# Two-layer modulated network with mLSTM and 31-tap convolution branches

A Trainium2 kernel in Tile, and a series of changes to it. Each change is traced through the code, then its result is given.

For each of two layers the kernel normalises and modulates the features, then runs a convolution branch in `u` and an mLSTM branch over four heads. It merges both under gates and adds the gated result to the residual. Dense products split weights and activations into high and low F32R parts and sum three matmuls per block in PSUM. ScalarE and VectorE evacuate those sums, while GpSimd takes some of the subtractions and state scaling. The 31-tap convolution is cut into small VectorE tasks in `filler`, which `fill` places between dense blocks. Tile derives all semaphores from tile accesses, and the pool tags decide which tiles share slots; `tc.issue_after` adds edges that keep chosen work behind a given instruction of its engine.

## The inputs

The reference program's inputs, by name, type and shape:

~~~text
x_prompt: float32 [1, 512, 1024]
x_sample: float32 [8, 1, 1024]
c_prompt: float32 [1, 1024]
c_sample: float32 [8, 1024]
state_mlstm_C: float32 [2, 8, 4, 256, 256]
state_mlstm_n: float32 [2, 8, 4, 256]
state_mlstm_m: float32 [2, 8, 4]
state_mlstm_conv: float32 [2, 8, 3, 1024]
state_conv: float32 [2, 8, 30, 1024]
w_ada: float32 [2, 1024, 3072]
b_ada: float32 [2, 3072]
norm_w: float32 [2, 1024]
w_in: float32 [2, 1024, 7168]
mconv_w: float32 [2, 4, 1024]
mconv_b: float32 [2, 1024]
w_q: float32 [2, 4, 256, 256]
w_k: float32 [2, 4, 256, 256]
w_v: float32 [2, 4, 256, 256]
w_gate: float32 [2, 3072, 8]
b_gate: float32 [2, 8]
gn_w: float32 [2, 1024]
skip: float32 [2, 1024]
w_br_m: float32 [2, 1024, 1024]
cconv_w: float32 [2, 31, 1024]
cconv_b: float32 [2, 1024]
cln_w: float32 [2, 1024]
cln_b: float32 [2, 1024]
w_br_c: float32 [2, 1024, 1024]
w_out: float32 [2, 1024, 1024]
final_norm_w: float32 [1024]
~~~

## The kernel

This version passes the check below. Parts that the changes do not touch are left out, as marked.

~~~python
from contextlib import ExitStack
import numpy as np
import concourse.bacc as bacc
import concourse.bass as bass
import concourse.tile as tile
from concourse import mybir
from concourse.bass_utils import run_bass_kernel_spmd
from concourse.masks import make_identity
F32 = mybir.dt.float32
F32R = mybir.dt.float32r
I32 = mybir.dt.int32
AF = mybir.ActivationFunctionType
ALU = mybir.AluOpType
AX = mybir.AxisListType
PSUM = bass.MemoryType.PSUM
DRAM = bass.MemoryType.DRAM
L = 2
D = 1024
KT = D // 128
TP = 512
TS = 8
T = TP + TS
HT = T // 2
QT = T // 4
ET = T // 8
H = 4
DH = 256
# ... lines 28 to 32 left out
EPS = 1e-6
NEG = -1e30
NPAIR = 40
RAWB = 2
S8B = 3
WB = 3
T5B = 4
KO = 6
M_SPLIT = 4
F_V = 10
F_QK = 8
F_H = 0
F_GM = 7
F_Z = 7
F_ZL = 0
O_BADA = 0
O_NORM = 24
O_WG = 0
O_MCB = O_WG + 192
O_GN = O_MCB + 8
O_SKIP = O_GN + 8
O_CCB = O_SKIP + 8
O_CLW = O_CCB + 8
O_CLB = O_CLW + 8
O_MCW = O_CLB + 8
O_CCW = O_MCW + KT * W4
NV = O_CCW + KT * W31
PR_GAB = 0
PR_XM = 8
PR_ZM = 12
PR_GMB = 16
PR_ZC = 24
PR_GC = 28
PR_BRC = 32
PR_OUT = 36
def build(nc, tc, ctx, ap):
    def pool(name, bufs=1, **kw):
        return ctx.enter_context(tc.tile_pool(name=name, bufs=bufs, **kw))
# ... lines 71 to 79 left out
    ident = const.tile([128, 128], F32, name="ident")
    make_identity(nc, ident)
    sel32 = const.tile([128, 32], F32, name="sel32")
    selt = tmp.tile([128, 32], F32, tag="t520", bufs=T5B, name="selt")
# ... lines 84 to 86 left out
    unused = const.tile([128, 1], F32, name="unused")
    v.tensor_reduce(out=unused, in_=sel32[:, 0:S0], op=ALU.add, axis=AX.X)
    ones = const.tile([128, 128], F32, name="ones")
    v.memset(ones, 1.0)
    selg = const.tile([128, 128], F32, name="selg")
# ... lines 92 to 96 left out
    selr = const.tile([128, 16], F32R, name="selr")
# ... lines 98 to 100 left out
    identr = const.tile([128, 128], F32R, name="identr")
    s.copy(identr, ident)
    mneg0 = tmp.tile([128, 128], F32, tag="t520", bufs=T5B, name="mneg0")
# ... lines 104 to 106 left out
    mneg = const.tile([128, 128], F32R, name="mneg")
    s.copy(mneg, mneg0)
    mk = const.tile([16, 4], F32, name="mk")
    g.memset(mk, 1.0)
    g.affine_select(out=mk, in_=mk, pattern=[[4, 4]], compare_op=ALU.is_gt, fill=0.0, base=4, channel_multiplier=-1)
    fnw = const.tile([128, KT], F32, name="fnw")
    nc.sync.dma_start(fnw, ap["fnw"])
    zq = const.tile([128, KT * TS * TS + 32], F32, name="zq")
    v.memset(zq, 0.0)
    ur = const.tile([128, TP], F32R, name="ur")
    v.memset(ur.bitcast(F32), 0.0)
    vtok = const.tile([128, V1], F32, name="vtok")
    v.memset(vtok, 1.0)
    def pm(name, tag="m", bufs=3):
        return psp.tile([128, 512], F32, tag=tag, bufs=bufs, name=name)
    HALF = (slice(0, HT), slice(HT, T))
    class Pairs:
        def __init__(self, tag, dt, name):
            self.tiles = [big.tile([128, 2, T], dt, tag=f"{tag}{i}", name=name) for i in range(KT // 2)]
        def __getitem__(self, ix):
            _, k, c = ix
            return self.tiles[k // 2][:, k % 2, c]
        def tail(self, i, n):
            return self.tiles[i][:, :, T - n:T]
    def t520(name):
        return tmp.tile([128, T], F32, tag="t520", bufs=T5B, name=name)
    def rsqrt(vv, shape, tag):
        yi = sml.tile(shape, I32, tag="yi" + tag, bufs=1, name="yi")
        t = sml.tile(shape, F32, tag="yt" + tag, bufs=1, name="yt")
# ... lines 136 to 143 left out
    def split_w(src, n, w=1024, place=(None, None)):
        out = []
        for i in range(n):
            sl = wts.tile([128, w], F32, tag="raw", bufs=RAWB, name="raw")
            nc.sync.dma_start(sl, src[:, i * w:(i + 1) * w])
            if place[i]:
                hi, lo = (a[:, 0:w] for a in place[i])
            else:
                hi = wts.tile([128, w], F32R, tag="whi", bufs=WB, name="whi")
                lo = wts.tile([128, w], F32R, tag="wlo", bufs=WB, name="wlo")
            s.copy(hi, sl)
            g.tensor_tensor(out=lo, in0=sl, in1=hi.bitcast(F32), op=ALU.subtract)
            out.append((hi, lo))
        return out
    def dense(w, xh, xl, nk, evac, halves=(0, 1)):
        hi, lo = w
        for c in halves:
            p = pm("pd", "d")
            n = 0
            for k in range(nk):
                ws = slice(k * 128, (k + 1) * 128)
                for a, b in ((hi, xh), (hi, xl), (lo, xh)):
                    mm = te.matmul(p[:, 0:HT], a[:, ws], b[:, k, HALF[c]], start=(n == 0), stop=(n == 3 * nk - 1))
                    n += 1
            evac(HALF[c], p[:, 0:HT])
        return mm
    def col_sums(acc, src, first, last):
        for j in range(4):
            te.matmul(acc[32 * j:32 * j + 32, 0:QT], ones[:, 0:32], src[:, j * QT:(j + 1) * QT],
                      start=first, stop=last)
# ... lines 174 to 193 left out
    def presum(total, sq, first, cols=slice(0, T)):
        if first:
            g.tensor_copy(total[:, cols], sq[:, cols])
        else:
            g.tensor_tensor(out=total[:, cols], in0=total[:, cols], in1=sq[:, cols], op=ALU.add)
    def rstd_of(acc):
        var = sml.tile([128, QT], F32, tag="var", bufs=1, name="var")
        v.tensor_scalar(out=var, in0=acc[:, 0:QT], scalar1=1.0 / D, scalar2=EPS, op0=ALU.mult, op1=ALU.add)
        return rsqrt(var, [128, QT], "q")
    cT = const.tile([128, KT, 32], F32, name="cT")
    v.memset(cT, 0.0)
    cin = tmp.tile([128, KT, 9], F32, tag="t520", bufs=T5B, name="cin")
    nc.sync.dma_start(cin, ap["cT"])
    s.activation(cT[:, :, 0:9], cin, AF.Silu)
    def dense_pair(w0, w1, xh, xl, evac0, evac1, hook):
# ... lines 209 to 213 left out
        def step(acc, k):
            (hi, lo), c, p, _ = acc
            ws = slice(k * 128, (k + 1) * 128)
            for i, (a, b) in enumerate(((hi, xh), (hi, xl), (lo, xh))):
                te.matmul(p[:, 0:HT], a[:, ws], b[:, k, HALF[c]], start=(k == 0 and i == 0),
                          stop=(k == KT - 1 and i == 2))
        for k in range(KO):
            for acc in accs:
# ... lines 222 to 227 left out
    def ada_start(l):
        avec = sml.tile([128, 32], F32, tag="avec", bufs=2, name="avec")
        nc.sync.dma_start(avec, ap["avec"][l])
        mod = sml.tile([128, 24, 9], F32, tag="mod", bufs=2, name="mod")
        sa = sml.tile([128, KT, 9], F32, tag="sa", bufs=2, name="sa")
        return avec, mod, sa
    def ada_tile(tag):
        if tag in "kv":
            return [big.tile([128, 2, 512], F32, tag=f"{tag}{i}", name="wada") for i in range(4)]
        raw = big.tile([128, 4, 2, 512], F32, tag=tag, name="wada")
        return [raw[:, i] for i in range(4)]
    def ada_half(l, c, raw, kp, eng=nc.sync):
        for i in range(kp, kp + 2):
            eng.dma_start(raw[i], ap["w_ada"][l, c, i])
    def ada_load(l, c, tag):
        raw = ada_tile(tag)
        for kp in range(0, 4, 2):
            ada_half(l, c, raw, kp)
        return raw
    def ada_chunk(l, adas, c, tag, ps=("m", 3)):
        return ada_mul(adas, c, ada_load(l, c, tag), ps)
    def ada_mul(adas, c, raw, ps=("m", 3), stream=False):
        vec, mod, sa = adas
        acc = pm("ada", *ps)
        for n in range(KT):
            k = n if stream else KT - 1 - n
            r = 32 * (k % 4)
            te.matmul(acc[r:r + 32, :], cT[:, k, :], raw[k // 2][:, k % 2, :], start=(n < 4), stop=(n >= 4))
        asb = t520("asb")
        s.copy(asb[:, 0:512], acc)
        def tail():
            pt = pm("adat", *ps)
            ks = slice(c * 4, c * 4 + 4)
            for i in range(4):
                te.matmul(pt[:, i * 9:i * 9 + 9], asb[:, i * 128:(i + 1) * 128], sel32[:, 0:9], start=True, stop=True)
            v.tensor_tensor(out=mod[:, ks, :], in0=pt[:, 0:36].rearrange("p (m r) -> p m r", r=9),
                            in1=vec[:, O_BADA + c * 4:O_BADA + c * 4 + 4].unsqueeze(2).to_broadcast([128, 4, 9]),
                            op=ALU.add)
            if c < 4:
                o = 2 * c
                v.scalar_tensor_tensor(out=sa[:, o:o + 2, :], in0=mod[:, 4 * c:4 * c + 2, :], scalar=1.0,
                                       in1=vec[:, O_NORM + o:O_NORM + o + 2].unsqueeze(2).to_broadcast([128, 2, 9]),
                                       op0=ALU.add, op1=ALU.mult)
        return tail
    def shift_at(k):
        return 4 * (k // 2) + 2 + k % 2
    def pcol(vec, o, k):
        return vec[:, o + k:o + k + 1]
    def split_act(hi, lo, src, eng=None):
        s.copy(hi, src)
        (eng or v).tensor_tensor(out=lo, in0=src, in1=hi.bitcast(F32), op=ALU.subtract)
    def residual(x, xo, mod, m):
        def ev(c, p):
            n = HT if c is HALF[0] else HT - TS
            v.scalar_tensor_tensor(out=x[:, m, c.start:c.start + n], in0=p[:, 0:n], scalar=mod[:, 16 + m, 0:1],
                                   in1=xo[:, c.start:c.start + n], op0=ALU.mult, op1=ALU.add)
            if n < HT:
                ts_ = sml.tile([128, TS], F32, tag="ots", bufs=2, name="ots")
                v.tensor_tensor(out=ts_, in0=p[:, n:HT], in1=mod[:, 16 + m, 1:9], op=ALU.mult)
                ev.last = v.tensor_tensor(out=x[:, m, TP:T], in0=ts_, in1=xo[:, TP:T], op=ALU.add)
        return ev
    def last_out(x, x_src, mod, mh, ml):
        accs = [pm("rmsn"), pm("rmsn")]
        total = s8.tile([128, T], F32, tag="s4", bufs=2, name="total")
        w = {}
        xo = big.tile([128, KT, T], F32, tag="u", name="xo")
        for k in range(0, KT, 2):
            nc.sync.dma_start(xo[:, k:k + 2], x_src[:, k:k + 2])
        def half(m, c):
            ev = residual(x, xo[:, m], mod, m)
            dense(w[m], mh, ml, KT, ev, (c,))
            sq = t520("sqo")
            s.activation(sq[:, HALF[c]], x[:, m, HALF[c]], AF.Square)
            if m < KT - 1:
# ... lines 302 to 309 left out
        def inv_rms(c):
            var = sml.tile([128, ET], F32, tag="var", bufs=1, name="var")
            v.tensor_scalar(out=var, in0=accs[c][:, 0:ET], scalar1=1.0 / D, scalar2=EPS, op0=ALU.mult, op1=ALU.add)
            return rsqrt(var, [128, ET], "q")
        def spread(r):
            p = pm("frb")
            for j in range(4):
                te.matmul(p[:, j * ET:(j + 1) * ET], ident[:, 32 * j:32 * j + 1].to_broadcast([128, 128]), r,
                          start=True, stop=True)
            rbs = t520("rbs")
            s.copy(rbs[:, 0:HT], p[:, 0:HT])
            return p, rbs
        def write(c, p, rbs, order):
            for k0 in order:
                for k in (k0, k0 + 1):
                    if k < 6:
                        v.tensor_tensor(out=x[:, k, HALF[c]], in0=x[:, k, HALF[c]], in1=p[:, 0:HT], op=ALU.mult)
                    else:
                        g.tensor_tensor(out=x[:, k, HALF[c]], in0=x[:, k, HALF[c]], in1=rbs[:, 0:HT], op=ALU.mult)
                nc.sync.dma_start(ap["o_y"][:, k0:k0 + 2, HALF[c]], x[:, k0:k0 + 2, HALF[c]])
        def place(i):
            if KT - M_SPLIT <= i < KT - 2:
                b = i - (KT - M_SPLIT)
                return tuple(big.tile([128, 2, T], F32R, tag=f"k{2 * b + j}", name="wk").rearrange("p a t -> p (a t)")
                             for j in range(2))
# ... lines 335 to 352 left out
    x = big.tile([128, KT, T], F32, tag="xc", name="x")
# ... lines 354 to 358 left out
    for l in range(L):
# ... lines 360 to 364 left out
        if l == 0:
            raws += [ada_load(l, c, "vku"[c - 1]) for c in range(1, 4)]
            def scale_x(ks):
                for k in ks:
                    for c in range(2):
                        v.tensor_tensor(out=x[:, k, HALF[c]], in0=x[:, k, HALF[c]], in1=rb[c], op=ALU.mult)
            scale_x(range(2))
            ada_mul(adas, 0, raws[0], ("d", 3), True)()
        hh = big.tile([128, KT, T], F32R, tag="hh", name="hh")
        hl = big.tile([128, KT, T], F32R, tag="hl", name="hl")
        def norm_in(k):
# ... lines 376 to 390 left out
            if k % 2 == 1:
                ks = slice(k - 1, k + 1)
                hs = sml.tile([128, 2, TS], F32, tag="hs", bufs=2, name="hs")
# ... lines 394 to 401 left out
        def hook(k):
            nonlocal u
            if l == 0 and k % 2 == 1:
                c = (k + 1) // 2
                ada_mul(adas, c, raws[c], stream=True)()
                for i in range(2):
                    norm_in(2 * c + i)
            if k == KO - 1:
                u = big.tile([128, KT, T], F32, tag="u", name="u")
# ... lines 411 to 415 left out
        filler = []
        def fill(n):
            for _ in range(min(n, len(filler))):
                filler.pop(0)()
        vec = sml.tile([128, NV], F32, tag="vec", bufs=1, name="vec")
        nc.sync.dma_start(vec, ap["vec"][l])
        rows = sml.tile([48, 9], F32, tag="rows", bufs=1, name="rows")
        nc.sync.dma_start(rows, ap["rows"][l])
        def conv31_sample(k):
            us = sml.tile([128, W31, TS], F32, tag="us", bufs=1, name="us")
# ... lines 426 to 428 left out
            pr = tmp.tile([128, W31, TS], F32, tag="t520", bufs=T5B, name="upr")
# ... lines 430 to 434 left out
        def conv31_tasks(k):
            acc = []
            def wcol(sft):
                o = O_CCW + k * W31 + W31 - 1 - sft
                return vec[:, o:o + 1]
            def first():
                acc.extend(psp.tile([128, TP], F32, tag="cv", bufs=2, name="cv") for _ in range(2))
                v.tensor_scalar(out=acc[0], in0=u[:, k, 0:TP], scalar1=wcol(0), scalar2=pcol(vec, O_CCB, k),
                                op0=ALU.mult, op1=ALU.add)
            def second():
                v.memset(acc[1][:, 0:2], 0.0)
                v.tensor_scalar(out=acc[1][:, 2:TP], in0=u[:, k, 0:TP - 2], scalar1=wcol(2), scalar2=None,
                                op0=ALU.mult)
            def tap(a, sft):
                v.scalar_tensor_tensor(out=acc[a][:, sft:TP], in0=u[:, k, 0:TP - sft], scalar=wcol(sft),
                                       in1=acc[a][:, sft:TP], op0=ALU.mult, op1=ALU.add)
            def last():
                o = t520("co")
                v.scalar_tensor_tensor(out=o[:, 1:TP], in0=u[:, k, 0:TP - 1], scalar=wcol(1),
                                       in1=acc[1][:, 1:TP], op0=ALU.mult, op1=ALU.add)
                v.tensor_copy(u[:, k, 0:1], acc[0][:, 0:1])
                v.tensor_tensor(out=u[:, k, 1:TP], in0=acc[0][:, 1:TP], in1=o[:, 1:TP], op=ALU.add)
            return [first, second] + [lambda sft=sft: tap(1 - sft % 2, sft) for sft in range(3, W31)] + [last]
        def gab_b(k, raw=False, w=None):
            wb, wa = w or split_w(ap["wst"][l, PR_GAB + k], 2)
            sg = t520("sg")
            def evb(c, p):
                if raw or w:
                    s.copy(sg[:, c], p)
                    if w and c is HALF[1]:
                        s.activation(sg, sg, AF.Sigmoid)
                else:
                    s.activation(sg[:, c], p, AF.Sigmoid)
            def eva(c, p):
                v.tensor_tensor(out=u[:, k, c], in0=p, in1=sg[:, c], op=ALU.mult)
            def gab_a():
                if w:
                    dense_pair(wb, wa, hh, hl, evb, eva, hook)
                    mm = None
                else:
                    mm = dense(wa, hh, hl, KT, eva)
                nc.sync.dma_start(ap["o_conv_p"][l, :, k], u[:, k, TP - W31 + 1:TP])
                conv31_sample(k)
                filler.extend(conv31_tasks(k))
                return mm
            if not w:
                dense(wb, hh, hl, KT, evb)
                if raw:
                    s.activation(sg, sg, AF.Sigmoid)
            return gab_a
        def gab(k, raw=False, w=None):
            return gab_b(k, raw, w)()
        mtail = sml.tile([128, KT, W4 - 1], F32, tag="mtail", name="mtail")
        def proj(w, src, dst, h, sc):
            for m in range(2):
                wm = tuple(a[:, m * 256:(m + 1) * 256] for a in w)
                if sc is None:
                    dense(wm, src[:, 0], src[:, 1], 2, lambda c, p: s.copy(dst[:, 2 * h + m, c], p))
                else:
                    mm = dense(wm, src[:, 0], src[:, 1], 2,
                               lambda c, p: s.activation(dst[:, 2 * h + m, c], p, AF.Copy, scale=sc))
            return mm if sc is not None else None
        def do_xm(h):
            ws = split_w(ap["wst"][l, PR_XM + h], 2)
            xm = s8.tile([128, 2, T], F32, tag="s4", bufs=2, name="xm")
            xms = s8.tile([128, 2, 2, T], F32R, tag="s8", bufs=S8B, name="xms")
            acs = sml.tile([128, 2, TS], F32, tag="acs", bufs=2, name="acs")
            for j in range(2):
                k = 2 * h + j
                def ev(c, p):
                    s.copy(xm[:, j, c], p)
                    s.copy(xms[:, 0, j, c], p)
                dense(ws[j], hh, hl, KT, ev)
                v.tensor_tensor(out=xms[:, 1, j], in0=xm[:, j], in1=xms.bitcast(F32)[:, 0, j], op=ALU.subtract)
                g.tensor_copy(mtail[:, k, :], xm[:, j, TP - W4 + 1:TP])
                cw = O_MCW + k * W4
                ac = pm("ac")
                s.activation(ac, xm[:, j, 0:TP], AF.Copy, scale=vec[:, cw + 3:cw + 4])
                for sft in range(1, W4):
                    v.scalar_tensor_tensor(out=ac[:, sft:TP], in0=xm[:, j, 0:TP - sft],
                                           scalar=vec[:, cw + 3 - sft:cw + 4 - sft], in1=ac[:, sft:TP],
                                           op0=ALU.mult, op1=ALU.add)
                s.activation(xc[:, k, 0:TP], ac, AF.Silu, bias=pcol(vec, O_MCB, k))
            xw = sml.tile([128, 2, W4, TS], F32, tag="xw", bufs=2, name="xw")
            nc.sync.dma_start(xw[:, :, 0:W4 - 1], ap["mconv"][l, h])
            v.tensor_copy(xw[:, :, W4 - 1], xm[:, :, TP:T])
            nc.sync.dma_start(ap["o_mconv_s"][l, h], xw[:, :, 1:W4])
            xp = sml.tile([128, 2, W4, TS], F32, tag="xp", bufs=2, name="xp")
# ... lines 523 to 525 left out
            for j in range(2):
                s.activation(xc[:, 2 * h + j, TP:T], acs[:, j], AF.Silu, bias=pcol(vec, O_MCB, 2 * h + j))
            return xms
        def do_v(h, xms):
            proj(split_w(ap["wqkv"][l, h][:, 1024:1536], 1, 512)[0], xms, vv, h, None)
        def do_qk(h):
            w = split_w(ap["wqkv"][l, h][:, 0:1024], 1)[0]
            xcs = s8.tile([128, 2, 2, T], F32R, tag="s8", bufs=S8B, name="xcs")
            for j in range(2):
                k = 2 * h + j
                s.copy(xcs[:, 0, j], xc[:, k, :])
                v.tensor_tensor(out=xcs[:, 1, j], in0=xc[:, k, :], in1=xcs.bitcast(F32)[:, 0, j], op=ALU.subtract)
                g.tensor_scalar(out=xc[:, k, :], in0=xc[:, k, :], scalar1=pcol(vec, O_SKIP, k), scalar2=1.0,
                                op0=ALU.mult, op1=ALU.mult)
            proj(tuple(a[:, 0:512] for a in w), xcs, q, h, None)
            return proj(tuple(a[:, 512:1024] for a in w), xcs, kk, h, DH ** -0.5)
        gab(0, w=w01)
        if l == 0:
            gtails = [ada_chunk(l, adas, 4, "q"), ada_chunk(l, adas, 5, "v")]
        else:
            gtails.append(ada_mul(adas, *raws.pop(0)))
        for tail in gtails:
            tail()
        xc = big.tile([128, KT, T], F32, tag="xc", name="xc")
        q = big.tile([128, KT, T], F32, tag="q", name="q")
        kk = Pairs("k", F32, "kk")
        vv = Pairs("v", F32, "vv")
        xms = {0: do_xm(0)}
        for h in range(H):
            if h + 1 < H:
                xms[h + 1] = do_xm(h + 1)
            else:
                gab(1)
            fill(F_V)
            do_v(h, xms.pop(h))
            mm = do_qk(h)
            fill(F_QK)
        nc.sync.dma_start(ap["o_mconv_p"][l], mtail)
        gsb = t520("gsb")
        mkx = t520("mkx")
        s.copy(mkx[0:16, 0:TP].rearrange("p (b c) -> p b c", b=4), mk.unsqueeze(2).to_broadcast([16, 4, 128]))
        g4 = s8.tile([48, 4, T], F32, tag="s8", bufs=S8B, name="g4")
        gif, ge, gw, logf = (g4[:, i, :] for i in range(4))
        sxt = s8.tile([128, 2 * T], F32, tag="s4", bufs=2, name="sxt")
# ... lines 570 to 572 left out
        srcs = [(t, 2 * h + j) for h in range(H) for t in (2, 0, 1) for j in range(2)]
        pgs = [pm("pg") for _ in HALF]
        with tc.issue_after(mm.ins):
            for r in range(6):
                for n, c in enumerate(HALF):
                    for j in range(4):
                        t, k = srcs[r * 4 + j]
                        o = O_WG + (t * 8 + k) * 8
                        te.matmul(pgs[n][32 * j:32 * j + 32, 0:HT], vec[:, o:o + 32], (q, kk, vv)[t][:, k, c],
                                  start=(r == 0), stop=(r == 5))
        for n, c in enumerate(HALF):
            s.copy(gsb[:, c], pgs[n][:, 0:HT])
            pf = pm("pf")
            te.matmul(pf[:, 0:HT], selg, gsb[:, c], start=True, stop=True)
# ... lines 587 to 608 left out
        lms = sml.tile([16, TS], F32, name="lms")
        mn = sml.tile([16, TS], F32, name="mn")
# ... lines 611 to 613 left out
        sx = sml.tile([16, 3, TS], F32, name="sx")
# ... lines 615 to 626 left out
        stT = sml.tile([128, 4, 36], F32, name="stT")
        v.tensor_copy(stT, pt.rearrange("p (b r) -> p b r", b=4)[:, :, 0:36])
        en = sml.tile([128, 4, 4], F32, name="en")
# ... lines 630 to 635 left out
        prod = tmp.tile([128, KT, 32], F32, tag="t520", bufs=T5B, name="prod")
# ... lines 637 to 644 left out
        qk = sml.tile([128, 1], F32, name="qk")
        v.tensor_copy(qk, pv_[:, 256:257])
        vsc = dr.tile([TS, H, V1], F32, name="vsc", tag="vsc", bufs=2)
# ... lines 648 to 652 left out
        bc = sml.tile([128, 2, 4, TS], F32, name="bc")
        sp = sml.tile([128, 3], F32, name="sp")
        wsk = sml.tile([128, H, 2, TS], F32, name="wsk")
# ... lines 656 to 667 left out
        qc = sml.tile([128, V1], F32, name="qc")
        def sample(b):
            cb = s8.tile([128, KT, V1], F32, tag="s8", bufs=S8B, name="cb")
            nc.sync.dma_start(cb, ap["C0"][l, b])
            vb = s8.tile([128, H, V1], F32, tag="s4", bufs=2, name="vb")
            nc.sync.dma_start(vb.rearrange("p h c -> p (h c)"),
                              vsc[b].rearrange("h c -> (h c)").partition_broadcast(128))
            p = pm("pqc")
            for j in range(2):
                for h in range(H):
                    k = 2 * h + j
                    o = (k * TS + b) * TS
                    te.matmul(p[32 * h:32 * h + 32, 0:V1], zq[:, o:o + 32], cb[:, k, :],
                              start=(j == 0), stop=(j == 1))
            if b == 0:
                v.tensor_copy(qc, p[:, 0:V1])
            else:
                v.tensor_tensor(out=qc, in0=qc, in1=p[:, 0:V1], op=ALU.add)
            def update():
                for h in range(H):
                    g.tensor_scalar(out=cb[:, 2 * h:2 * h + 2, :], in0=cb[:, 2 * h:2 * h + 2, :],
                                    scalar1=bc[:, 0, h, b:b + 1], scalar2=1.0, op0=ALU.mult, op1=ALU.mult)
                    for j in range(2):
                        v.scalar_tensor_tensor(out=cb[:, 2 * h + j, :], in0=vb[:, h, :], scalar=wsk[:, h, j, b:b + 1],
                                               in1=cb[:, 2 * h + j, :], op0=ALU.mult, op1=ALU.add)
                nc.sync.dma_start(ap["o_C_s"][l, b], cb)
            return update
        NG = 4 * H + 1
        hvs = [q[:, 2 * h:2 * h + 2, :].rearrange("p a c -> p (a c)")[:, 0:4 * V1].rearrange(
            "p (a c) -> p a c", a=4) for h in range(H)]
        mv = sml.tile([128, NG, 2], F32, name="mv")
        dn = sml.tile([128, NG], F32, name="dn")
        scl = sml.tile([128, 2, NG], F32, name="scl")
        def stats(o, src, enx):
            n = src.shape[1]
            for a in range(n):
                bs = sml.tile([128, 6], F32, tag="bst", bufs=2, name="bst")
                v.bn_stats(bs, src[:, a, 0:DH])
                v.bn_aggr(mv[:, o + a], bs)
            den = src[:, :, DH]
            v.scalar_tensor_tensor(out=dn[:, o:o + n], in0=den, scalar=-1.0, in1=enx, op0=ALU.mult, op1=ALU.max)
            v.tensor_tensor(out=dn[:, o:o + n], in0=dn[:, o:o + n], in1=den, op=ALU.max)
        def norm_scales():
            v.tensor_scalar(out=dn, in0=dn, scalar1=1e21, scalar2=EPS ** 0.5, op0=ALU.min, op1=ALU.mult)
            v.tensor_tensor(out=dn, in0=dn, in1=dn, op=ALU.mult)
            v.tensor_tensor(out=dn, in0=dn, in1=mv[:, :, 1], op=ALU.add)
            y = rsqrt(dn, [128, NG], "g")
            v.tensor_copy(scl[:, 0], y)
            v.scalar_tensor_tensor(out=scl[:, 1], in0=mv[:, :, 0], scalar=-1.0, in1=y, op0=ALU.mult, op1=ALU.mult)
        def normalise(o, src):
            for a in range(src.shape[1]):
                g.tensor_scalar(out=src[:, a, 0:DH], in0=src[:, a, 0:DH], scalar1=scl[:, 0, o + a:o + a + 1],
                                scalar2=scl[:, 1, o + a:o + a + 1], op0=ALU.mult, op1=ALU.add)
        NB = [TP - 128 * i for i in range(4)]
        OB = [0, 512, 896, 1152]
        def tok_major(src, h, a):
            p = pm("ptok")
            for b in range(2):
                for j in range(2):
                    o = (b * 2 + j) * 128
                    t0 = (2 * a + b) * 128
                    te.transpose(p[:, o:o + 128], src[:, 2 * h + j, t0:t0 + 128], ident)
            return p
        def mul3(p, first, last, ah, al, bh, bl):
            for n, (a, b) in enumerate(((ah, bh), (ah, bl), (al, bh))):
                te.matmul(p, a, b, start=(first and n == 0), stop=(last and n == 2))
        def mlstm(h):
            hv = hvs[h]
            ws = sml.tile([128, 4], F32, tag="wsl", bufs=2, name="wsl")
            st = {}
            def values():
                v1l = tmp.tile([128, 4, V2], F32R, tag="v1", bufs=1, name="v1l")
# ... lines 740 to 742 left out
                v1h = big.tile([128, 4, V2], F32R, tag=f"v{h}", name="v1h")
                st["v1h"] = v1h
                for a in range(2):
                    pa = p[a].rearrange("p (b c) -> p b c", b=2)
                    vs = v1h[:, 2 * a:2 * a + 2, 0:DH]
                    s.copy(vs, pa)
                    v.tensor_tensor(out=v1l[:, 2 * a:2 * a + 2, 0:DH], in0=pa, in1=vs.bitcast(F32), op=ALU.subtract)
                v.memset(v1h[:, :, DH:V2].bitcast(F32), 1.0)
            def scores():
                Ph = tmp.tile([128, 1280], F32R, tag="Ph", bufs=1, name="Ph")
                Pl = tmp.tile([128, 1280], F32R, tag="Pl", bufs=1, name="Pl")
                st["P"] = Ph, Pl
                for i in range(4):
                    n, t0 = NB[i], 128 * i
                    pu = pm("pu")
                    p = pm("pds")
                    r = 4 * i + h
                    te.matmul(pu[:, 0:n], selr[:, r:r + 1].to_broadcast([128, 128]), ur[:, t0:TP],
                              start=True, stop=False)
                    te.matmul(pu[:, 0:128], identr, mneg, start=False, stop=True)
                    for j in range(2):
                        te.matmul(p[:, 0:n], kk[:, 2 * h + j, t0:t0 + 128], q[:, 2 * h + j, t0:TP],
                                  start=(j == 0), stop=(j == 1))
                    dd = t520("dd")
                    s.activation(dd[:, 0:n], pu[:, 0:n], AF.Exp, bias=stT[:, i, r:r + 1])
                    ps = slice(OB[i], OB[i] + n)
                    v.tensor_copy(ws[:, i:i + 1], dd[:, n - 1:n])
                    v.tensor_tensor(out=dd[:, 0:n], in0=dd[:, 0:n], in1=p[:, 0:n], op=ALU.mult)
                    s.copy(Ph[:, ps], dd[:, 0:n])
                    pl = g.tensor_tensor(out=Pl[:, ps], in0=dd[:, 0:n], in1=Ph[:, ps].bitcast(F32), op=ALU.subtract)
                return pl
            def keys():
                st["kwl"] = []
                p = [tok_major(kk, h, a) for a in range(2)]
                kwh = big.tile([128, 4, DH], F32R, tag=f"k{h}", name="kwh")
                st["kwh"] = kwh
                for a in range(2):
                    kt = tmp.tile([128, 2, DH], F32R, tag="t520", bufs=T5B, name="kw")
                    for b in range(2):
                        i = 2 * a + b
                        pb = p[a][:, b * 256:(b + 1) * 256]
                        s.activation(kwh[:, i, :], pb, AF.Copy, scale=ws[:, i:i + 1])
                        v.scalar_tensor_tensor(out=kt[:, b, :], in0=pb, scalar=ws[:, i:i + 1],
                                               in1=kwh[:, i, :].bitcast(F32), op0=ALU.mult, op1=ALU.subtract)
                        st["kwl"].append(kt[:, b, :])
            def apply():
                Ph, Pl = st["P"]
                for lb in range(4):
                    p = pm("ppv")
                    for i in range(lb + 1):
                        o = OB[i] + (lb - i) * 128
                        mul3(p[:, 0:V2], i == 0, i == lb, Ph[:, o:o + 128], Pl[:, o:o + 128],
                             st["v1h"][:, i, :], st["v1l"][:, i, :])
                    s.copy(hv[:, lb], p[:, 0:V1])
                stats(4 * h, hv, en[:, :, h])
            def memory():
                for j in range(2):
                    p = pm("pcf")
                    js = slice(j * 128, (j + 1) * 128)
                    for i in range(4):
                        mul3(p[:, 0:V2], i == 0, i == 3, st["kwh"][:, i, js], st["kwl"][i][:, js],
                             st["v1h"][:, i, :], st["v1l"][:, i, :])
                    cf = tmp.tile([128, V1], F32, tag="t520", bufs=T5B, name="cf")
                    s.copy(cf, p[:, 0:V1])
                    nc.sync.dma_start(ap["o_C_p"][l, h, :, j], cf)
            return values, scores, keys, apply, memory
        def mlstm_out(h):
            hv = hvs[h]
            for j in range(2):
                pt = pm("pth")
                for a in range(4):
                    te.transpose(pt[:, a * 128:(a + 1) * 128], hv[:, a, j * 128:(j + 1) * 128], ident)
                xs = xc[:, 2 * h + j, 0:TP]
                v.scalar_tensor_tensor(out=xs, in0=pt, scalar=pcol(vec, O_GN, 2 * h + j), in1=xs,
                                       op0=ALU.mult, op1=ALU.add)
        nxt = None
        for h in range(H):
            values, scores, keys, apply, memory = mlstm(h)
            values()
            pl = scores()
            if h == 0:
                sample_factors()
            updates = [sample(2 * h + i) for i in range(2)]
            if nxt:
                nxt()
            apply()
            keys()
            with tc.issue_after(pl.ins):
                updates[0]()
            nxt = gab_b(h + 3, True)
            memory()
            updates[1]()
            fill(F_H)
        s1 = sml.tile([128, 1], F32, name="s1")
        v.tensor_tensor(out=s1, in0=sp[:, 1:2], in1=qk, op=ALU.mult)
        nt = tmp.tile([128, V1], F32, tag="t520", bufs=T5B, name="nt")
        v.tensor_scalar(out=nt, in0=vtok, scalar1=s1, scalar2=None, op0=ALU.mult)
        v.scalar_tensor_tensor(out=nt, in0=qc, scalar=sp[:, 0:1], in1=nt, op0=ALU.mult, op1=ALU.add)
        hn = nt.unsqueeze(1)
# ... lines 842 to 847 left out
        for h in range(H):
            mlstm_out(h)
        mm = gab(7)
        pt = pm("pths")
        with tc.issue_after(mm.ins):
            for j in range(2):
                te.transpose(pt[:, j * 128:(j + 1) * 128], hn[:, 0, j * 128:(j + 1) * 128], ident)
        hsm = t520("hsm")[:, 0:KT * TS].rearrange("p (h j b) -> p h j b", h=H, j=2)
        for j in range(2):
            v.tensor_tensor(
                out=hsm[:, :, j, :],
                in0=pt[:, j * 128:(j + 1) * 128].rearrange("p (h c) -> p h c", h=H)[:, :, S0:32],
                in1=vec[:, O_GN:O_GN + 8].rearrange("p (h j) -> p h j", j=2)[:, :, j:j + 1].to_broadcast(
                    [128, H, TS]), op=ALU.mult)
        v.tensor_tensor(out=xc[:, :, TP:T], in0=xc[:, :, TP:T], in1=hsm.rearrange("p h j b -> p (h j) b"),
                        op=ALU.add)
        hmh = big.tile([128, KT, T], F32R, tag="q", name="hmh")
        hml = Pairs("k", F32R, "hml")
        for m0 in range(0, KT, 2):
            ws = split_w(ap["wst"][l, PR_ZM + m0 // 2], 2)
            for j in range(2):
                m = m0 + j
                sz = t520("sz")
                dense(ws[j], hh, hl, KT, lambda c, p: s.activation(sz[:, c], p, AF.Silu))
                v.tensor_tensor(out=xc[:, m, :], in0=xc[:, m, :], in1=sz, op=ALU.mult)
                split_act(hmh[:, m, :], hml[:, m, 0:T], xc[:, m, :])
                fill(F_Z if m < KT - 1 else F_ZL)
        def layer_norm():
            acc = pm("lnm")
            for k in range(KT):
                col_sums(acc, u[:, k, :], k == 0, k == KT - 1)
            mean = sml.tile([128, QT], F32, tag="var", bufs=1, name="mean")
            v.tensor_scalar(out=mean, in0=acc[:, 0:QT], scalar1=1.0 / D, scalar2=None, op0=ALU.mult)
            mb = col_bcast(mean, "mb")
            acc = pm("lnv")
            total = s8.tile([128, T], F32, tag="s4", bufs=2, name="total")
            for k in range(KT):
                for c in range(2):
                    v.tensor_tensor(out=u[:, k, HALF[c]], in0=u[:, k, HALF[c]], in1=mb[c], op=ALU.subtract)
                sq = t520("lsq")
                s.activation(sq, u[:, k, :], AF.Square)
                if k < KT - 1:
                    presum(total, sq, k == 0)
                else:
                    col_sums(acc, total, True, False)
                    col_sums(acc, sq, False, True)
            rb = col_bcast(rstd_of(acc), "lrb")
            for k in range(KT):
                for c in range(2):
                    v.scalar_tensor_tensor(out=u[:, k, HALF[c]], in0=u[:, k, HALF[c]], scalar=pcol(vec, O_CLW, k),
                                           in1=rb[c], op0=ALU.mult, op1=ALU.mult)
                s.activation(u[:, k, :], u[:, k, :], AF.Silu, bias=pcol(vec, O_CLB, k))
        mrg = Pairs("v", F32, "mrg")
        if l + 1 < L:
            adas = ada_start(l + 1)
            raw = ada_load(l + 1, 0, "xc")
        for m in range(KT):
            wg, wb = split_w(ap["wst"][l, PR_GMB + m], 2)
            sg = t520("sgm")
            dense(wg, hh, hl, KT, lambda c, p: s.activation(sg[:, c], p, AF.Sigmoid))
            def ev(c, p):
                i = v.tensor_tensor(out=mrg[:, m, c], in0=p, in1=sg[:, c], op=ALU.mult)
                with tc.issue_after(i.ins):
                    fill(F_GM)
            mm = dense(wb, hmh, hml, KT, ev)
            if l + 1 < L and m == 3:
                with tc.issue_after(mm.ins):
                    tail = ada_mul(adas, 0, raw)
        sgc = Pairs("k", F32, "sgc")
        if l + 1 < L:
            tail()
            tail = ada_chunk(l + 1, adas, 1, "q")
        for m0 in range(0, KT, 2):
            ws = split_w(ap["wst"][l, PR_GC + m0 // 2], 2)
            for j in range(2):
                mm = dense(ws[j], hh, hl, KT, lambda c, p: s.activation(sgc[:, m0 + j, c], p, AF.Sigmoid))
            fill(16)
            if m0 == 2:
                fill(1000)
                with tc.issue_after(mm.ins):
                    layer_norm()
        if l + 1 < L:
            tail()
        zh = big.tile([128, KT, T], F32R, tag="xc", name="zh")
        zl = big.tile([128, KT, T], F32R, tag="q", name="zl")
        for m0 in range(0, KT, 2):
            ws = split_w(ap["wst"][l, PR_ZC + m0 // 2], 2)
            for j in range(2):
                m = m0 + j
                sz = t520("szc")
                dense(ws[j], hh, hl, KT, lambda c, p: s.activation(sz[:, c], p, AF.Silu))
                v.tensor_tensor(out=u[:, m, :], in0=u[:, m, :], in1=sz, op=ALU.mult)
                split_act(zh[:, m, :], zl[:, m, :], u[:, m, :])
        if l + 1 < L:
            raws = [(2, ada_load(l + 1, 2, "u"))]
        mh = big.tile([128, KT, T], F32R, tag="hh", name="mh")
        ml = big.tile([128, KT, T], F32R, tag="hl", name="ml")
        for m0 in range(0, KT, 2):
            ws = split_w(ap["wst"][l, PR_BRC + m0 // 2], 2)
            for j in range(2):
                m = m0 + j
                t = t520("yc")
                dense(ws[j], zh, zl, KT,
                      lambda c, p: v.tensor_tensor(out=t[:, c], in0=p, in1=sgc[:, m, c], op=ALU.mult))
                v.tensor_tensor(out=mrg[:, m, 0:T], in0=mrg[:, m, 0:T], in1=t, op=ALU.add)
                split_act(mh[:, m, :], ml[:, m, :], mrg[:, m, 0:T])
        x = big.tile([128, KT, T], F32, tag="xc", name="xr")
        if l + 1 < L:
            xd = dr.tile([128, KT, T], F32, name="xd")
        if l + 1 == L:
            last_out(x, x_src, mod, mh, ml)
            break
        acc = pm("rmsn")
        total = s8.tile([128, T], F32, tag="s4", bufs=2, name="total")
        for m0 in range(0, KT, 2):
            ws = split_w(ap["wst"][l, PR_OUT + m0 // 2], 2)
            for j in range(2):
                m = m0 + j
                xo = t520("xo")
                nc.sync.dma_start(xo, x_src[:, m, :])
                mm = dense(ws[j], mh, ml, KT, residual(x, xo, mod, m))
                sq = t520("sqo")
                s.activation(sq, x[:, m, :], AF.Square)
                if m < KT - 1:
                    presum(total, sq, m == 0)
                else:
                    col_sums(acc, total, True, False)
                    col_sums(acc, sq, False, True)
# ... lines 976 to 987 left out
OUTS = {
# ... lines 989 to 998 left out
def lay_out(i):
    i = {k: np.asarray(a) for k, a in i.items()}
    c = np.ascontiguousarray
    def feat(a):
        return c(np.moveaxis(a.reshape(a.shape[:-1] + (KT, 128)), -1, 0))
    def vecs(a):
        return np.moveaxis(a.reshape(L, -1, 128), 2, 1)
    def blocks(w):
        n = w.shape[2] // 128
        return np.transpose(w.reshape(L, KT, 128, n, 128), (0, 3, 2, 1, 4)).reshape(L, n, 128, 1024)
# ... lines 1009 to 1013 left out
    def inter(a, b):
        return np.stack([a, b], axis=2).reshape(L, 16, 128, 1024)
# ... lines 1016 to 1020 left out
    def order(a):
        shift, scale, gate = np.split(a, 3, axis=-1)
        lead = a.shape[:-1]
        ss = np.stack([scale.reshape(lead + (4, 256)), shift.reshape(lead + (4, 256))], axis=-2)
        return np.concatenate([ss.reshape(lead + (2 * D,)), gate], axis=-1)
# ... lines 1026 to 1028 left out
    def taps(a, w):
        return np.transpose(a.reshape(L, w, KT, 128), (0, 3, 2, 1)).reshape(L, 128, KT * w)
# ... lines 1031 to 1035 left out
    rows[:, 0:16, 0] = np.tile(i["b_gate"][:, 0:4], (1, 4))
    rows[:, 32:48, 0] = np.tile(i["b_gate"][:, 4:8], (1, 4))
    rows[:, 0:16, 1:9] = np.tile(np.swapaxes(i["state_mlstm_m"], 1, 2), (1, 4, 1))
# ... lines 1039 to 1058 left out
def kernel(**inputs):
    arrays = lay_out(inputs)
    nc = bacc.Bacc("TRN2", target_bir_lowering=False, num_devices=1, dynamic_dma_scratch_size=1024)
    ap = {n: nc.dram_tensor(n, a.shape, mybir.dt.from_np(a.dtype), kind="ExternalInput").ap()
          for n, a in arrays.items()}
    for n, shape in OUTS.items():
        ap[n] = nc.dram_tensor(n, shape, F32, kind="ExternalOutput").ap()
# ... lines 1066 to 1070 left out
~~~

## The check

Each version is built for the chip and then run in the instruction-level simulator with its race detector on. The run must end, and the outputs must be finite and agree with the reference within bounds. A version can fail by a data race (a PSUM bank conflict among them), a semaphore race, a deadlock, NaN or inf, wrong values, a read of memory that it has not written, or a refusal by the build. The simulator fills memory that was never written with NaN and refuses most reads of bytes that still belong to an earlier tile. Tile gives a tile its slot at its first write; tiles of one tag take their slots in the order in which the code first writes them, while other ready work may be reordered; a deadlock over slots is found when the kernel is built.

## Change 1, to the kernel above

~~~diff
--- before.py
+++ after.py
@@ -899,8 +899,10 @@
                 s.activation(u[:, k, :], u[:, k, :], AF.Silu, bias=pcol(vec, O_CLB, k))
         mrg = Pairs("v", F32, "mrg")
         if l + 1 < L:
+            late = adas
             adas = ada_start(l + 1)
-            raw = ada_load(l + 1, 0, "xc")
+            turns = [(late, l, 4), (late, l, 5), (adas, l + 1, 0)]
+            raw = ada_load(*turns[0][1:], "xc")
         for m in range(KT):
             wg, wb = split_w(ap["wst"][l, PR_GMB + m], 2)
             sg = t520("sgm")
@@ -910,9 +912,13 @@
                 with tc.issue_after(i.ins):
                     fill(F_GM)
             mm = dense(wb, hmh, hml, KT, ev)
-            if l + 1 < L and m == 3:
+            if l + 1 < L and m % 2 == 1 and turns:
+                who, _, c = turns.pop(0)
                 with tc.issue_after(mm.ins):
-                    tail = ada_mul(adas, 0, raw)
+                    tail = ada_mul(who, c, raw)
+                if turns:
+                    raw = ada_load(*turns[0][1:], "xc")
+                    tail()
         sgc = Pairs("k", F32, "sgc")
         if l + 1 < L:
             tail()
@@ -922,10 +928,9 @@
             for j in range(2):
                 mm = dense(ws[j], hh, hl, KT, lambda c, p: s.activation(sgc[:, m0 + j, c], p, AF.Sigmoid))
             fill(16)
-            if m0 == 2:
-                fill(1000)
-                with tc.issue_after(mm.ins):
-                    layer_norm()
+        fill(1000)
+        with tc.issue_after(mm.ins):
+            layer_norm()
         if l + 1 < L:
             tail()
         zh = big.tile([128, KT, T], F32R, tag="xc", name="zh")
@@ -934,7 +939,9 @@
             ws = split_w(ap["wst"][l, PR_ZC + m0 // 2], 2)
             for j in range(2):
                 m = m0 + j
-                sz = t520("szc")
+                if m % 3 == 0:
+                    szs = s8.tile([128, 3, T], F32, tag="s8", bufs=S8B, name="szc")
+                sz = szs[:, m % 3, :]
                 dense(ws[j], hh, hl, KT, lambda c, p: s.activation(sz[:, c], p, AF.Silu))
                 v.tensor_tensor(out=u[:, m, :], in0=u[:, m, :], in1=sz, op=ALU.mult)
                 split_act(zh[:, m, :], zl[:, m, :], u[:, m, :])
~~~

The change runs three modulation chunks in turn through tag `xc` during the merge loop, moves `layer_norm` behind the whole `sgc` loop, and keeps `szc` in thirds of an `s8` tile. Two things are to be checked: whether each `raw` meets its own `who` and `c` in `ada_mul` before the next load takes `xc`, and whether every `szs` slice is written and read within its tile's lifetime.

`turns` holds `(late, l, 4)`, `(late, l, 5)` and `(adas, l + 1, 0)`, and `raw` starts with the first. At `m` = 1 `turns.pop(0)` gives `late` and 4, `ada_mul(who, c, raw)` is traced, and then `raw` is loaded from the new `turns[0]`, chunk 5. At `m` = 3 that pairs with `late` and 5, and chunk 0 of layer 1 is loaded; `m` = 5 consumes it, and at `m` = 7 the list is empty. Each load's first write to `xc` waits for the eight matmuls that read the previous `raw`. `tail()` runs within turns 1 and 2, and the third runs after the loop, so every pairing holds. Chunks 4 and 5 repeat the values already in layer 0's `mod`.

`szs` is created at `m` = 0, 3 and 6, and `m % 3` selects thirds 0 to 2. Each third is written by both halves of `dense` and read by the next multiply within the same `m`. Three tiles meet S8B = 3 slots, and 3 * 520 = 1560 floats fit under the 2080 of `xms`. `fill(1000)` empties `filler` before the moved `layer_norm` reads `u`.

Verdict: it passes the check.

Result: the version passed the check.

## Change 2, on top of change 1

~~~diff
--- before.py
+++ after.py
@@ -251,16 +251,16 @@
         acc = pm("ada", *ps)
         for n in range(KT):
             k = n if stream else KT - 1 - n
-            r = 32 * (k % 4)
-            te.matmul(acc[r:r + 32, :], cT[:, k, :], raw[k // 2][:, k % 2, :], start=(n < 4), stop=(n >= 4))
-        asb = t520("asb")
-        s.copy(asb[:, 0:512], acc)
+            for j in range(4):
+                mm = te.matmul(acc[32 * j:32 * j + 32, 0:128], cT[:, k, :],
+                               raw[k // 2][:, k % 2, j * 128:(j + 1) * 128], start=(n == 0), stop=(n == KT - 1))
+        asb = sml.tile([128, 128], F32, tag="asb", bufs=2, name="asb")
+        s.copy(asb, acc[:, 0:128])
         def tail():
             pt = pm("adat", *ps)
             ks = slice(c * 4, c * 4 + 4)
-            for i in range(4):
-                te.matmul(pt[:, i * 9:i * 9 + 9], asb[:, i * 128:(i + 1) * 128], sel32[:, 0:9], start=True, stop=True)
-            v.tensor_tensor(out=mod[:, ks, :], in0=pt[:, 0:36].rearrange("p (m r) -> p m r", r=9),
+            te.transpose(pt[:, 0:128], asb, ident)
+            v.tensor_tensor(out=mod[:, ks, :], in0=pt[:, 0:128].rearrange("p (m r) -> p m r", r=32)[:, :, 0:9],
                             in1=vec[:, O_BADA + c * 4:O_BADA + c * 4 + 4].unsqueeze(2).to_broadcast([128, 4, 9]),
                             op=ALU.add)
             if c < 4:
@@ -540,12 +540,10 @@
             proj(tuple(a[:, 0:512] for a in w), xcs, q, h, None)
             return proj(tuple(a[:, 512:1024] for a in w), xcs, kk, h, DH ** -0.5)
         gab(0, w=w01)
-        if l == 0:
-            gtails = [ada_chunk(l, adas, 4, "q"), ada_chunk(l, adas, 5, "v")]
-        else:
+        if l:
             gtails.append(ada_mul(adas, *raws.pop(0)))
-        for tail in gtails:
-            tail()
+            for tail in gtails:
+                tail()
         xc = big.tile([128, KT, T], F32, tag="xc", name="xc")
         q = big.tile([128, KT, T], F32, tag="q", name="q")
         kk = Pairs("k", F32, "kk")
@@ -928,9 +926,10 @@
             for j in range(2):
                 mm = dense(ws[j], hh, hl, KT, lambda c, p: s.activation(sgc[:, m0 + j, c], p, AF.Sigmoid))
             fill(16)
-        fill(1000)
-        with tc.issue_after(mm.ins):
-            layer_norm()
+            if m0 == 2:
+                fill(1000)
+                with tc.issue_after(mm.ins):
+                    layer_norm()
         if l + 1 < L:
             tail()
         zh = big.tile([128, KT, T], F32R, tag="xc", name="zh")
@@ -939,9 +938,7 @@
             ws = split_w(ap["wst"][l, PR_ZC + m0 // 2], 2)
             for j in range(2):
                 m = m0 + j
-                if m % 3 == 0:
-                    szs = s8.tile([128, 3, T], F32, tag="s8", bufs=S8B, name="szc")
-                sz = szs[:, m % 3, :]
+                sz = t520("szc")
                 dense(ws[j], hh, hl, KT, lambda c, p: s.activation(sz[:, c], p, AF.Silu))
                 v.tensor_tensor(out=u[:, m, :], in0=u[:, m, :], in1=sz, op=ALU.mult)
                 split_act(zh[:, m, :], zl[:, m, :], u[:, m, :])
~~~

The change accumulates each modulation chunk as four 128-column blocks in four PSUM quadrants, transposes it once, drops layer 0's early chunks 4 and 5, and restores the former `layer_norm` and `szc` code. Two things are to be checked: whether `pt` delivers to `mod` the same features and rows as before, and whether `mod[:, 16:24]` of layer 0 is written before `residual` reads it.

`cT` has 32 columns, rows 0 to 8 of the conditioning and zeros after them. Each of the 32 matmuls writes `acc[32 * j:32 * j + 32, 0:128]`, and block `j` sums all eight `k`. Its `start=(n == 0)` clears only its own quadrant of the bank: the Trainium skill's PSUM page states that groups in different quadrants are independent.

Row 32j + r of `asb` holds row r of features j * 128 to j * 128 + 127, and all 128 rows are written. `te.transpose(pt[:, 0:128], asb, ident)` puts it in column 32j + r. The rearrange with `r=32` and `[:, :, 0:9]` takes block j, row r into `mod[:, 4 * c + j, r]`, the same features and rows that the sum through `sel32` delivered. Each slot of the new `asb` tag is freed by that tile's own `te.transpose`, which needs no later `asb`.

With `if l:`, layer 0's gates come from the turns. `late` is layer 0's triple; the turns at `m` = 1 and `m` = 3 trace `ada_mul` for chunks 4 and 5 and then `tail()`, which writes `mod[:, 16:20]` and `mod[:, 20:24]`. `residual(x, xo, mod, m)` stands after the merge loop, so Tile's read-after-write tracking orders its read behind both writes.

Verdict: it passes the check.

Result: the version passed the check.

## Change 3, to the kernel above

~~~diff
--- before.py
+++ after.py
@@ -782,13 +782,14 @@
                         i = 2 * a + b
                         pb = p[a][:, b * 256:(b + 1) * 256]
                         s.activation(kwh[:, i, :], pb, AF.Copy, scale=ws[:, i:i + 1])
-                        v.scalar_tensor_tensor(out=kt[:, b, :], in0=pb, scalar=ws[:, i:i + 1],
-                                               in1=kwh[:, i, :].bitcast(F32), op0=ALU.mult, op1=ALU.subtract)
+                        last = v.scalar_tensor_tensor(out=kt[:, b, :], in0=pb, scalar=ws[:, i:i + 1],
+                                                      in1=kwh[:, i, :].bitcast(F32), op0=ALU.mult, op1=ALU.subtract)
                         st["kwl"].append(kt[:, b, :])
+                return last
             def apply():
                 Ph, Pl = st["P"]
                 for lb in range(4):
-                    p = pm("ppv")
+                    p = pm("ppv", "cv", 2)
                     for i in range(lb + 1):
                         o = OB[i] + (lb - i) * 128
                         mul3(p[:, 0:V2], i == 0, i == lb, Ph[:, o:o + 128], Pl[:, o:o + 128],
@@ -825,14 +826,13 @@
             updates = [sample(2 * h + i) for i in range(2)]
             if nxt:
                 nxt()
+            kw = keys()
             apply()
-            keys()
-            with tc.issue_after(pl.ins):
+            with tc.issue_after(pl.ins), tc.issue_after(kw.ins):
                 updates[0]()
+                updates[1]()
             nxt = gab_b(h + 3, True)
             memory()
-            updates[1]()
-            fill(F_H)
         s1 = sml.tile([128, 1], F32, name="s1")
         v.tensor_tensor(out=s1, in0=sp[:, 1:2], in1=qk, op=ALU.mult)
         nt = tmp.tile([128, V1], F32, tag="t520", bufs=T5B, name="nt")
~~~

The change runs `keys` before `apply`, issues both updates behind `pl` and `kw`, drops `fill(F_H)`, and moves the `ppv` tiles to PSUM tag `cv`. Two things are to be checked: whether each `ppv` tile can get one of the two `cv` slots given when the `conv31_tasks` accumulators release theirs, and whether the `kw` tiles keep their `t520` slots until `memory` has read them.

`conv31_tasks` yields `first`, `second`, 28 taps and `last`, 31 tasks. `first` and `second` write two `cv` tiles, which `last` reads at the end. Heads 0 to 2 offer 54 fills and exhaust the tasks of `gab(0)`. `gab(1)` queues 31 more at `h` = 3, of which `fill(F_V)` and `fill(F_QK)` run 10 + 8 = 18. The other 13 come in the code after the mLSTM heads, so `acc` of `k` = 1 holds 2 of 2 `cv` slots.

Head 0's `ppv` therefore waits for `last`. `last` writes `co` of tag `t520`, whose first write must follow those of head 1's four `dd` tiles. Those fill the T5B = 4 slots and leave only after `s.copy(Ph[:, ps], dd[:, 0:n])`. Tag `Ph` has one slot, held by head 0 until its `apply` has read it, and that `apply` waits for `ppv`. The circle is closed.

`memory` reads both `kw` tiles through `st["kwl"]`, and Tile keeps their `t520` slots until those reads. That place holds, but no order of ready work frees a `cv` slot.

Verdict: it deadlocks.

Result: the version deadlocked.

~~~text
DeadlockException: Deadlock detected!
Tile v1l_2372 (needed by I-2373, InstMemset from kernel.py::740) is waiting for a slot of tag 'v1' of pool 'tmp' (bufs=1); all of that tag's slots are held by v1l_2066.
Tile vec_7779 (needed by I-7780, InstDMACopy from kernel.py::421) is waiting for a slot of tag 'vec' (without tag= or offset=, a tile's tag is its name) of pool 'sml' (bufs=1); all of that tag's slots are held by vec_290.
Tile wada_6551 (needed by I-6552, InstDMACopy from kernel.py::241) is waiting for a slot of tag 'u' of pool 'big' (bufs=1); all of that tag's slots are held by u_465.
Tile wada_4292 (needed by I-4293, InstDMACopy from kernel.py::241) is waiting for a slot of tag 'xc' of pool 'big' (bufs=1); all of that tag's slots are held by xc_551.
[cut]
~~~

## Change 4, to the kernel above

~~~diff
--- before.py
+++ after.py
@@ -782,13 +782,14 @@
                         i = 2 * a + b
                         pb = p[a][:, b * 256:(b + 1) * 256]
                         s.activation(kwh[:, i, :], pb, AF.Copy, scale=ws[:, i:i + 1])
-                        v.scalar_tensor_tensor(out=kt[:, b, :], in0=pb, scalar=ws[:, i:i + 1],
-                                               in1=kwh[:, i, :].bitcast(F32), op0=ALU.mult, op1=ALU.subtract)
+                        last = v.scalar_tensor_tensor(out=kt[:, b, :], in0=pb, scalar=ws[:, i:i + 1],
+                                                      in1=kwh[:, i, :].bitcast(F32), op0=ALU.mult, op1=ALU.subtract)
                         st["kwl"].append(kt[:, b, :])
+                return last
             def apply():
                 Ph, Pl = st["P"]
                 for lb in range(4):
-                    p = pm("ppv")
+                    p = pm("ppv", "d")
                     for i in range(lb + 1):
                         o = OB[i] + (lb - i) * 128
                         mul3(p[:, 0:V2], i == 0, i == lb, Ph[:, o:o + 128], Pl[:, o:o + 128],
@@ -825,14 +826,13 @@
             updates = [sample(2 * h + i) for i in range(2)]
             if nxt:
                 nxt()
+            kw = keys()
             apply()
-            keys()
-            with tc.issue_after(pl.ins):
+            with tc.issue_after(pl.ins), tc.issue_after(kw.ins):
                 updates[0]()
+                updates[1]()
             nxt = gab_b(h + 3, True)
             memory()
-            updates[1]()
-            fill(F_H)
         s1 = sml.tile([128, 1], F32, name="s1")
         v.tensor_tensor(out=s1, in0=sp[:, 1:2], in1=qk, op=ALU.mult)
         nt = tmp.tile([128, V1], F32, tag="t520", bufs=T5B, name="nt")
~~~

The change runs `keys` before `apply`, issues both updates behind `pl` and `kw`, drops `fill(F_H)`, and moves the `ppv` tiles to PSUM tag `d`. Two things are to be checked: whether the `ppv` tiles and the `dense` accumulators that share tag `d` always release slots for one another, and whether the edges from `pl` and `kw` to both updates leave an order without a cycle.

Tag `d` has three slots. A `pd` tile is filled by 3 * `nk` matmuls and drained by its own `evac`. A `ppv` tile is filled by 3 * (`lb` + 1) matmuls and drained by `s.copy(hv[:, lb], p[:, 0:V1])`. In a head the code order is the `pd` tiles of `nxt()`, four `ppv`, then those of `gab_b`. The operands of `ppv` come from `values` and `scores` of that head, ahead of it in the code. The `evac` of `gab_b` needs a `t520` slot for `sg`; two `kw`, one `sg` and one `cf` at a time make T5B = 4. No tile of `d` waits for a later one, so slots always return.

`pl` is the last GpSimd subtraction of `scores` and `kw` the last VectorE instruction of `keys`, both traced before the `with`. The edges put each update's `g.tensor_scalar` behind `pl` and its `v.scalar_tensor_tensor` behind `kw`. `scores` and `keys` read neither `cb` nor `vb` and use no slot of `s8` or `s4`, so neither waits for an update of its own head. Through the order of tag `m`, `keys` follows that head's `pqc` tiles, whose `cb` slots come at worst from updates of the head before. All edges point backward. With `F_H = 0`, the dropped `fill(F_H)` popped nothing.

Verdict: it passes the check.

Result: the version passed the check.

## Change 5, on top of change 2

~~~diff
--- before.py
+++ after.py
@@ -910,13 +910,9 @@
                 with tc.issue_after(i.ins):
                     fill(F_GM)
             mm = dense(wb, hmh, hml, KT, ev)
-            if l + 1 < L and m % 2 == 1 and turns:
-                who, _, c = turns.pop(0)
+            if l + 1 < L and m == 3:
                 with tc.issue_after(mm.ins):
-                    tail = ada_mul(who, c, raw)
-                if turns:
-                    raw = ada_load(*turns[0][1:], "xc")
-                    tail()
+                    tail = ada_mul(adas, 0, raw)
         sgc = Pairs("k", F32, "sgc")
         if l + 1 < L:
             tail()
~~~

The change replaces the merge loop's three modulation turns by a single `ada_mul(adas, 0, raw)` at `m == 3`, leaving the definition of `turns` and the load before the loop as they are. Two things are to be checked: whether `raw` holds chunk 0 of layer `l + 1` when `ada_mul` reads it, and whether `mod[:, 16:24]` of layer 0 is written before `residual` reads it.

`turns[0]` is still `(late, l, 4)`, so `raw = ada_load(*turns[0][1:], "xc")` fetches chunk 4 of layer 0. `ada_mul(adas, 0, raw)` at `m == 3` takes it for chunk 0 of layer 1 and its `tail` writes layer 1's `mod[:, 0:4]`. This is a fault, but its numbers are finite and show only when outputs are compared.

In layer 0, `ada_mul(adas, 0, raws[0], ("d", 3), True)()` and `hook` with `c` = 1, 2, 3 fill `mod[:, 0:16]`. In the version it starts from, `mod[:, 16:24]` came from the turns with `who` equal to `late` and `c` equal to 4 and 5; `gtails.append` stands under `if l:` and serves layer 1 only. The change removes both turns, and no `ada_mul` takes `late` any more.

Layer 0's output loop then calls `residual(x, xo, mod, m)`, whose first instruction reads `scalar=mod[:, 16 + m, 0:1]`, at `m` = 0 column 16. Those bytes of layer 0's `mod` were not written, and the simulator refuses the read. It is met in layer 0, before layer 1 uses the misplaced chunk.

Verdict: it reads memory that it has not written, or goes out of bounds.

Result: the version read memory that it had not written, or went out of bounds.

~~~text
RuntimeError: Attempt to read data for sbuf tensor mod_181 (id: 33) accessed memory that's uninitialized
~~~
